# A change to a kernel

A Trainium2 kernel in Tile for eight cores. Each change is traced through the code before it is run; then its result is given, and at the end why.

## The inputs

From the reference program:

~~~python
D_MODEL = 1024
BATCH = 1
SEQ = 1024
DEPTH = 2
N_MIXERS = 2
HEAD_DIM = 64
N_ATTN_HEADS = D_MODEL // (2 * HEAD_DIM)
ATTN_QK_DIM = 2 * N_ATTN_HEADS * HEAD_DIM
ATTN_V_DIM = N_ATTN_HEADS * 2 * HEAD_DIM
NA_HEADS = D_MODEL // HEAD_DIM
GRID_W = 64
NA_KH = 8
NA_KW = 16
D_FF = 2816
CONV_W = 3
Q_BLOCK = 128
LN_EPS = 1e-5
RMS_EPS = 1e-5
kernel_name = "hybrid_diffattn_natten_convffn_deepnorm"
~~~

The reference program's inputs, by name, type and shape, before any split over the cores:

~~~text
x: bfloat16 [1, 1024, 1024]
attn_w_qkv: bfloat16 [1, 1024, 3072]
attn_w_o: bfloat16 [1, 1024, 1024]
attn_lambda: bfloat16 [1, 4, 64]
attn_subln_g: bfloat16 [1, 128]
na_w_qkv: bfloat16 [1, 1024, 3072]
na_b_qkv: bfloat16 [1, 3072]
na_rpb: bfloat16 [1, 16, 15, 31]
na_w_o: bfloat16 [1, 1024, 1024]
na_b_o: bfloat16 [1, 1024]
ffn_w_in: bfloat16 [2, 1024, 5632]
ffn_b_in: bfloat16 [2, 5632]
ffn_conv_w: bfloat16 [2, 3, 5632]
ffn_conv_b: bfloat16 [2, 5632]
ffn_w_out: bfloat16 [2, 2816, 1024]
ffn_b_out: bfloat16 [2, 1024]
ln_g: bfloat16 [2, 2, 1024]
ln_b: bfloat16 [2, 2, 1024]
~~~

## The kernel

This version passes the check below.

~~~python
import numpy as np
import ml_dtypes
from concourse import bass, mybir
from concourse.libnrt import PhysicalAddress, logical_to_physical_core_id
from concourse.replica_groups import get_dma_mask_from_physical
AX = ("core_a", "core_b", "hbm")
G8 = [list(range(8))]
BF = mybir.dt.bfloat16
F32 = mybir.dt.float32
ACTF = mybir.ActivationFunctionType
ALU = mybir.AluOpType
ENG = mybir.EngineType
ALPHA = float(4.0 ** 0.25)
LN_EPS = 1e-5
RMS_EPS = 1e-5
LAM0 = 0.2
NEG = -30000.0
def input_shard_spec():
    return {"x": (None, AX, None), "na_rpb": (None, AX, None, None)}
def _tables():
    core = np.zeros((8, 128, 8), np.float32)
    for r in range(8):
        core[r, :, 0] = -(2.0 ** -(r + 1))
        core[r, :, 1] = 0.0 if r == 0 else 1.0
        core[r, :, 2] = 0.0 if r == 7 else 1.0
        core[r, :, 3] = -1.0 if r == 0 else 0.0
        core[r, :, 4] = -1.0 if r == 7 else 0.0
        core[r, 0, 5] = -1.0
        core[r, 1, 6] = 1.0
    eye = np.eye(128, dtype=np.float32)
    sel = np.zeros((128, 2, 2, 128), np.float32)
    win = np.zeros((128, 82), np.float32)
    for h in range(2):
        for a in range(2):
            for rr in range(2):
                for c in range(32):
                    q, p = a * 32 + c, h * 64 + rr * 32 + c
                    sel[h * 64 + 63 - q, a, rr, p] = 1.0
                    s0 = min(max(q - 8, 0), 48) - a * 24
                    win[p, a * 40:a * 40 + 40] = NEG
                    win[p, a * 40 + s0:a * 40 + s0 + 16] = 0.0
                    win[p, 80] = NEG if rr else 0.0
                    win[p, 81] = 0.0 if rr else NEG
    bf = ml_dtypes.bfloat16
    return core, eye.astype(bf), sel.reshape(128, 512).astype(bf), win
def kernel(tc, ins, outs):
    nc = tc.nc
    v, s, g, pe, sp = nc.vector, nc.scalar, nc.gpsimd, nc.tensor, nc.sync
    out = outs[0]
    x = ins["x"]
    t_core, t_perm, t_sel, t_win = _tables()
    d_core = nc.inline_tensor(t_core, name="t_core")
    d_perm = nc.inline_tensor(t_perm, name="t_perm")
    d_sel = nc.inline_tensor(t_sel, name="t_sel")
    d_win = nc.inline_tensor(t_win, name="t_win")
    d_rpb = nc.dram_tensor("rpb_pad", [30, 160], BF)
    ctx = []
    def enter(cm):
        r = cm.__enter__()
        ctx.append(cm)
        return r
    enter(tc.manual_schedule())
    const = enter(tc.sbuf_pool(name="const", bufs=1))
    ring = enter(tc.sbuf_pool(name="ring", bufs=6))
    ringo = enter(tc.sbuf_pool(name="ringo", bufs=4))
    wop = enter(tc.sbuf_pool(name="wop", bufs=1))
    work = enter(tc.sbuf_pool(name="work", bufs=2))
    psum = enter(tc.psum_pool(name="psum", bufs=1))
    def PS(name):
        return psum.tile([128, 1024], F32, tag="S", name=name, offset=0, bufs=2)
    def PF(name, dt=F32):
        return psum.tile([128, 512 if dt == F32 else 1024], dt, tag="F", name=name, offset=0, bufs=4)
    def PA(name, dt=F32):
        return psum.tile([128, 512 if dt == F32 else 1024], dt, tag="A", name=name, offset=8192, bufs=2)
    def PO(name, dt=F32):
        return psum.tile([128, 512 if dt == F32 else 1024], dt, tag="O", name=name, offset=12288, bufs=2)
    def warm(rhs, n, lhs=None):
        ps = PF("warm")
        for _ in range(n):
            pe.matmul(ps[:], ident if lhs is None else lhs, rhs, start=True, stop=True)
    xrp_cm = tc.sbuf_pool(name="xr", bufs=1)
    xrp = xrp_cm.__enter__()
    perm = const.tile([128, 128], BF, name="perm")
    ident = perm[:]
    core = const.tile([128, 8], F32, name="core")
    xown = xrp.tile([128, 1024], BF, name="xown")
    wq0 = xrp.tile([128, 8, 384], BF, name="wq0")
    lamv = xrp.tile([128, 256], BF, name="lamv")
    gsub_r = xrp.tile([128, 1], BF, name="gsub_r")
    win = const.tile([128, 82], F32, name="win")
    wq1 = const.tile([128, 8, 384], BF, name="wq1")
    s.dma_start(out=xown[:], in_=x[0, :, :])
    s.dma_start(out=perm[:], in_=d_perm[:, :])
    s.dma_start(out=lamv[:], in_=ins["attn_lambda"][0:1].rearrange("o a b -> o (a b)").to_broadcast([128, 256]))
    s.dma_start(out=gsub_r[:], in_=ins["attn_subln_g"][0, :].unsqueeze(1))
    pid_sp = sp.partition_id()
    pid_g = g.partition_id()
    def ldq(dst, w, j):
        sp.dma_start(out=dst[:, :, j * 128:(j + 1) * 128],
                     in_=w[0, :, bass.ds(pid_sp * 128 + j * 1024, 128)].rearrange("(c p) n -> p c n", p=128))
    ldq(wq0, ins["attn_w_qkv"], 1)
    sp.dma_start(out=core[:], in_=d_core[bass.ds(pid_sp, 1), :, :].rearrange("o p k -> (o p) k"))
    ldq(wq0, ins["attn_w_qkv"], 0)
    s.preload_act_table_set("natural_log_exp_and_others")
    dum = work.tile([128, 512], BF, name="dum", tag="sq")
    v.memset(dum[:], 0.0)
    warm(dum[:], 6, dum[:, 0:128])
    alibi = xrp.tile([128, 1920], F32, name="alibi")
    rp = xrp.tile([30, 160], BF, name="rp")
    g.memset(rp[:], 0.0)
    g.iota(alibi[:], [[-1, 1920]], base=896, channel_multiplier=1, allow_small_or_imprecise_dtypes=True)
    g.dma_start(out=rp[:, 64:95], in_=ins["na_rpb"][0].rearrange("h r k -> (h r) k"))
    qz0 = xrp.tile([128, 2, 1024], BF, name="qz0")
    v.memset(qz0[64:128, 0, :], 0.0)
    v.memset(qz0[0:64, 1, :], 0.0)
    ones = const.tile([128, 128], BF, name="ones")
    v.memset(ones[:], 1.0 / 1024)
    onesd = const.tile([128, 128], BF, name="onesd")
    v.memset(onesd[:], 1.0 / 128)
    st = const.tile([128, 8, 130], BF, name="st", tag="st")
    v.memset(st[:, 0, 0:1], 0.0)
    v.memset(st[:, 7, 129:130], 0.0)
    epsb = const.tile([128, 1], F32, name="epsb")
    v.memset(epsb[:], LN_EPS)
    xgs0 = [xrp.tile([128, 10, 2, 128], BF, name=f"xg0{i}") for i in range(4)]
    for t in xgs0:
        v.memset(t[:, 0, :, 127:128], 0.0)
        v.memset(t[:, 9, :, 0:1], 0.0)
    mine = xrp.tile([128, 8, 128], BF, name="mine")
    for i in range(4):
        ps = (PA if i % 2 == 0 else PO)("xt", BF)
        for c in range(2):
            pe.transpose(ps[:, c * 128:(c + 1) * 128], xown[:, (i * 2 + c) * 128:(i * 2 + c + 1) * 128], ident)
        (v.tensor_copy if i % 2 == 0 else s.copy)(mine[:, i * 2:i * 2 + 2, :], ps[:, 0:256].rearrange("p (c n) -> p c n", c=2))
    def alibi_part(lo, hi):
        v.tensor_scalar(alibi[:, lo:hi], alibi[:, lo:hi], core[:, 0:1], None, op0=ALU.mult)
        v.scalar_tensor_tensor(alibi[:, lo:hi], alibi[:, lo:hi], -1.0, alibi[:, lo:hi], op0=ALU.mult, op1=ALU.min)
    lp = const.tile([128, 2, 64], F32, name="lp")
    lsum = const.tile([128, 2], F32, name="lsum")
    lexp = const.tile([128, 2], F32, name="lexp")
    rs = const.tile([128, 2], F32, name="rs")
    nlam = const.tile([128, 1], F32, name="nlam")
    sabs = const.tile([128, 1], F32, name="sabs")
    reps = const.tile([128, 1], F32, name="reps")
    gsub = const.tile([128, 1], F32, name="gsub")
    def lam_a():
        lv = lamv[:].rearrange("p (a b c) -> p a b c", a=2, b=2)
        v.tensor_tensor(lp[:], lv[:, :, 0, :], lv[:, :, 1, :], op=ALU.mult)
        v.tensor_reduce(lsum[:], lp[:], axis=mybir.AxisListType.X, op=ALU.add)
        s.activation(lexp[:], lsum[:], ACTF.Exp)
    def lam_b():
        v.scalar_tensor_tensor(nlam[:], lexp[:, 1:2], -LAM0, lexp[:, 0:1], op0=ALU.add, op1=ALU.subtract)
        v.scalar_tensor_tensor(sabs[:], nlam[:], -1.0, nlam[:], op0=ALU.mult, op1=ALU.max)
        v.tensor_scalar(sabs[:], sabs[:], 1.0, None, op0=ALU.max)
        v.reciprocal(rs[:, 0:1], sabs[:])
        v.tensor_tensor(rs[:, 1:2], rs[:, 0:1], nlam[:], op=ALU.mult)
        v.tensor_tensor(reps[:], rs[:, 0:1], rs[:, 0:1], op=ALU.mult)
        v.tensor_scalar(reps[:], reps[:], RMS_EPS, 1e-19, op0=ALU.mult, op1=ALU.max)
        v.tensor_scalar(gsub[:], gsub_r[:], 1.0 - LAM0, None, op0=ALU.mult)
    alibi_part(896, 1920)
    alibi_part(0, 896)
    lam_a()
    lam_b()
    warm(dum[:], 9, dum[:, 0:128])
    with tc.collective(replica_groups=G8, shared_outs=[t[:] for t in xgs0], sems=4) as cc:
        incs = []
        for i, t in enumerate(xgs0):
            incs.append(cc.remote_dma_broadcast_einops(t[:, 1:9], mine[:, i * 2:i * 2 + 2, :], remote_sem=cc.sems[i],
                                                       repeat="R p c n -> S p R c n"))
        for i, t in enumerate(xgs0):
            cc.wait_inc(cc.sems[i], incs[i], acquire=[t[:]])
    g.dma_start(out=d_rpb[:, :], in_=rp[:])
    g.tensor_copy(wq0[0:1, 0, 256:257], xgs0[2][0:1, 1, 0, 0:1])
    ldq(wq0, ins["attn_w_qkv"], 2)
    sp.dma_start(out=win[:], in_=d_win[:, :])
    prow = [(xrp.tile([n, 128], BF, name=f"prow{i}"), n) for i, n in enumerate((88, 88, 88, 88, 88, 91))]
    rows = "l (a b) -> (l a) b"
    sp.dma_start(out=prow[0][0][:], in_=ins["ffn_b_in"][:, :].rearrange(rows, b=128))
    sp.dma_start(out=prow[1][0][:], in_=ins["ffn_conv_b"][:, :].rearrange(rows, b=128))
    for L in range(2):
        sp.dma_start(out=prow[2 + L][0][:], in_=ins["ffn_conv_w"][L, 0:2, :].rearrange(rows, b=128))
        sp.dma_start(out=prow[4][0][L * 44:(L + 1) * 44, :], in_=ins["ffn_conv_w"][L, 2:3, :].rearrange(rows, b=128))
    p5 = prow[5][0]
    sp.dma_start(out=p5[0:32, :], in_=ins["ln_g"][:, :, :].rearrange("l t (a b) -> (l t a) b", b=128))
    sp.dma_start(out=p5[32:64, :], in_=ins["ln_b"][:, :, :].rearrange("l t (a b) -> (l t a) b", b=128))
    sp.dma_start(out=p5[64:80, :], in_=ins["ffn_b_out"][:, :].rearrange(rows, b=128))
    sp.dma_start(out=p5[80:88, :], in_=ins["na_b_o"][:, :].rearrange(rows, b=128))
    sp.dma_start(out=p5[88:91, :],
                 in_=ins["na_b_qkv"][0, :].rearrange("(j n) -> j n", j=3)[:, bass.ds(pid_sp * 128, 128)])
    wo0 = wop.tile([128, 8, 1024], BF, name="wo", tag="wo")
    sp.dma_start(out=wo0[:], in_=ins["attn_w_o"][0].rearrange("(c p) n -> p c n", p=128))
    for j in (1, 0, 2):
        ldq(wq1, ins["na_w_qkv"], j)
    wi_t, wu_t = {}, {}
    def ld_in(L, gi, gate=None):
        w = wi_t[L, gi] = ring.tile([128, 8, 512], BF, name="wf", tag="wf")
        wi = ins["ffn_w_in"][L].rearrange("(c p) n -> p c n", p=128)
        for o, f0 in ((0, 0), (256, 2816)):
            if gate is not None:
                g.tensor_copy(w[0:1, 0, o:o + 1], gate)
            sp.dma_start(out=w[:, :, o:o + 256], in_=wi[:, :, f0 + gi * 256:f0 + (gi + 1) * 256])
    def ld_out(L, gi, gate=None):
        w = wu_t[L, gi] = ringo.tile([128, 2, 1024], BF, name="wu", tag="wu")
        if gate is not None:
            g.tensor_copy(w[0:1, 0, 0:1], gate)
        sp.dma_start(out=w[:], in_=ins["ffn_w_out"][L].rearrange("(c p) n -> p c n", p=128)[:, gi * 2:gi * 2 + 2, :])
    def prefill(L, gis, gate=None):
        for gi in gis:
            if gi < 6:
                ld_in(L, gi, gate)
            if 1 <= gi <= 4:
                ld_out(L, gi - 1, gate)
    def refill(L, also=lambda i: None):
        for gi in (6, 7, 8):
            ld_in(L, gi)
        ld_out(L, 4)
        ld_in(L, 9)
        ld_out(L, 5)
        ld_in(L, 10)
        for gi in range(6, 11):
            ld_out(L, gi)
        for i in range(2):
            also(i)
    kT = xrp.tile([128, 1024], BF, name="kT")
    vv = xrp.tile([128, 8, 128], BF, name="vv")
    def xgc0(c):
        return xgs0[c // 2][:, :, c % 2, :]
    def qk_mm(ps, j, hf, cs):
        for c in cs:
            pe.matmul(ps[:], wq0[:, c, j * 128:(j + 1) * 128], xgc0(c)[:, 1 + hf * 4:5 + hf * 4, :],
                      start=c == 0, stop=c == 7, skip_group_check=True)
    def q_evac(ps, hf, engs):
        cs = slice(hf * 512, hf * 512 + 512)
        for c, e in zip(range(2), engs):
            prt = slice(c * 64, c * 64 + 64)
            if e is s:
                s.activation(qz0[prt, c, cs], ps[prt, :], ACTF.Copy, scale=0.125)
            else:
                v.tensor_scalar(qz0[prt, c, cs], ps[prt, :], 0.125, None, op0=ALU.mult)
    def v_mm(hf):
        ps = PO("vp")
        for t in range(4):
            for c in range(8):
                pe.matmul(ps[:, t * 128:(t + 1) * 128], xgc0(c)[:, 1 + hf * 4 + t, :], wq0[:, c, 256:384],
                          start=c == 0, stop=c == 7)
        return ps
    def v_evac(ps, hf):
        s.copy(vv[:, hf * 4:hf * 4 + 4, :], ps[:].rearrange("p (t n) -> p t n", t=4))
    P = const.tile([128, 536], F32, name="par")
    xr0 = const.tile([128, 8, 130], F32, name="xr0", tag="xr")
    nabt = const.tile([128, 2, 14, 40], BF, name="nabt")
    nabi = const.tile([128, 2, 9, 40], BF, name="nabi")
    par = []
    for L in range(2):
        d = dict(b_in=P[:, 44 * L:44 * L + 44], cb=P[:, 88 + 44 * L:132 + 44 * L],
                 cw0=P[:, 176 + 88 * L:220 + 88 * L], cw1=P[:, 220 + 88 * L:264 + 88 * L],
                 cw2=P[:, 352 + 44 * L:396 + 44 * L])
        for t in range(2):
            o = 440 + (L * 2 + t) * 8
            d[f"g{t}"], d[f"b{t}"] = P[:, o:o + 8], P[:, o + 32:o + 40]
        d["bo"] = P[:, 504 + 8 * L:512 + 8 * L]
        d["cbias"] = const.tile([128, 44], F32, name=f"cbias{L}")
        d["corr"] = const.tile([128, 44, 2], F32, name=f"corr{L}")
        par.append(d)
    nabo = P[:, 520:528]
    bqs = P[:, 528:531]
    def params():
        ps = PF("pp", BF)
        o = 0
        for t, n in prow:
            pe.transpose(ps[:, o:o + n], t[0:n, :], ident[0:n, 0:n])
            o += n
        v.tensor_copy(P[:, 0:531], ps[:, 0:531])
    def conv_consts(L):
        d = par[L]
        cbias, corr = d["cbias"], d["corr"]
        g.tensor_tensor(cbias[:], d["cw0"], d["cw1"], op=ALU.add)
        g.tensor_tensor(cbias[:], cbias[:], d["cw2"], op=ALU.add)
        g.tensor_tensor(cbias[:], cbias[:], d["b_in"], op=ALU.mult)
        g.tensor_tensor(cbias[:], cbias[:], d["cb"], op=ALU.add)
        g.tensor_tensor(corr[:, :, 0], d["cw0"], d["b_in"], op=ALU.mult)
        g.tensor_tensor(corr[:, :, 1], d["cw2"], d["b_in"], op=ALU.mult)
        g.tensor_scalar(corr[:, :, 0], corr[:, :, 0], core[:, 3:4], None, op0=ALU.mult)
        g.tensor_scalar(corr[:, :, 1], corr[:, :, 1], core[:, 4:5], None, op0=ALU.mult)
        if L == 0:
            g.tensor_scalar(bqs[:, 0:1], bqs[:, 0:1], 0.125, None, op0=ALU.mult)
    kps = [PA("k") for _ in range(2)]
    qps = [PO("q") for _ in range(2)]
    for pc in range(4):
        cs = range(pc * 2, pc * 2 + 2)
        for hf in range(2):
            qk_mm(kps[hf], 1, hf, cs)
        qk_mm(qps[0], 0, 0, cs)
    s.copy(kT[:, 0:512], kps[0][:])
    v.tensor_copy(kT[:, 512:1024], kps[1][:])
    q_evac(qps[0], 0, (s, v))
    qk_mm(qps[1], 0, 1, range(4))
    def xr0_parts():
        g.tensor_scalar(xr0[:, :, 1:129], mine[:], ALPHA, None, op0=ALU.mult)
        for h in range(4):
            for i, (o, col) in enumerate(((0, 127), (2, 0))):
                g.tensor_scalar(xr0[:, h * 2:h * 2 + 2, i * 129:i * 129 + 1],
                                xgs0[h][:, bass.ds(pid_g + o, 1), :, col:col + 1].rearrange("p o c n -> p (o c) n"),
                                ALPHA, None, op0=ALU.mult)
    pp, l2s, dgs, aTs, pas = {}, {}, {}, {}, {}
    po_t = {}
    sps, sss = {}, {}
    def score_mm(qt, c):
        ps = sps[qt, c] = PS("sc")
        for hf in range(2):
            pe.matmul(ps[:, hf * 512:(hf + 1) * 512], qz0[:, c, qt * 128:(qt + 1) * 128],
                      kT[:, hf * 512:(hf + 1) * 512], start=True, stop=True)
    def score_max(qt, c):
        ssb = work.tile([128, 1024], F32, name="ssb", tag="f4", bufs=3)
        nm = work.tile([128, 1], F32, name="nm", bufs=4)
        v.tensor_tensor_reduce(ssb[:], sps.pop((qt, c))[:], alibi[:, 896 - 128 * qt:1920 - 128 * qt], -1.0, 3.0e38,
                               op0=ALU.add, op1=ALU.min, accum_out=nm[:])
        sss[qt, c] = (ssb, nm)
    def score_exp(qt, c):
        if c == 0:
            l2s[qt] = work.tile([128, 2], F32, name="l2", bufs=3)
        ssb, nm = sss.pop((qt, c))
        p = work.tile([128, 1024], BF, name="p", tag="p", bufs=6)
        s.activation(p[:], ssb[:], ACTF.Exp, bias=nm[:], scale=-1.0, accum_out=l2s[qt][:, c:c + 1])
        pp[qt, c] = p
    def recips(qt):
        rc = work.tile([128, 2], F32, name="rc")
        v.reciprocal(rc[:], l2s.pop(qt)[:])
        dg = dgs[qt] = work.tile([128, 2, 128], BF, name="dg", bufs=3)
        for c in range(2):
            g.tensor_scalar(dg[:, c, :], ident, rc[:, c:c + 1], rs[:, c:c + 1], op0=ALU.mult, op1=ALU.mult)
    def recip_last(qt, c):
        if c == 0:
            dgs[qt] = work.tile([128, 2, 128], BF, name="dg", bufs=3)
        rc = work.tile([128, 1], F32, name="rc1")
        v.reciprocal(rc[:], l2s[qt][:, c:c + 1])
        (g if c == 0 else v).tensor_scalar(dgs[qt][:, c, :], ident, rc[:], rs[:, c:c + 1], op0=ALU.mult, op1=ALU.mult)
    def transp(qt, hf):
        if hf == 0:
            aTs[qt] = work.tile([128, 8, 128], BF, name="aT", tag="aT", bufs=3)
        pa = pas[qt, hf] = PA("aT")
        for k4 in range(4):
            kc = hf * 4 + k4
            for c in range(2):
                pe.matmul(pa[:, k4 * 128:(k4 + 1) * 128], pp[qt, c][:, kc * 128:(kc + 1) * 128], dgs[qt][:, c, :],
                          start=c == 0, stop=c == 1)
    def transp_c(qt, c, hf):
        if hf == 0 and c == 0:
            aTs[qt] = work.tile([128, 8, 128], BF, name="aT", tag="aT", bufs=3)
        if c == 0:
            pas[qt, hf] = PA("aT")
        for k4 in range(4):
            kc = hf * 4 + k4
            pe.matmul(pas[qt, hf][:, k4 * 128:(k4 + 1) * 128], pp[qt, c][:, kc * 128:(kc + 1) * 128], dgs[qt][:, c, :],
                      start=c == 0 and k4 == 0, stop=c == 1, skip_group_check=True)
    def evac(qt, hf, e=None):
        src = pas.pop((qt, hf))[:].rearrange("p (k n) -> p k n", k=4)
        (e or (v.tensor_copy if hf == 0 else s.copy))(aTs[qt][:, hf * 4:hf * 4 + 4, :], src)
    def av(qt):
        if qt == 7:
            po_t[3.5] = PF("oT7")
        elif qt % 2 == 0:
            po_t[qt // 2] = PO("oT")
        po = po_t[3.5 if qt == 7 else qt // 2]
        o = (qt % 2) * 128 if qt < 7 else 0
        for kc in range(8):
            pe.matmul(po[:, o:o + 128], vv[:, kc, :], aTs[qt][:, kc, :], start=kc == 0, stop=kc == 7)
    sqs, rsts = {}, {}
    def rms1a(j, n=2, o=0):
        sq = sqs[j, o] = work.tile([128, 512], BF, name="sq", tag="sq")
        s.activation(sq[:, 0:n * 128], po_t[j][:, o * 128:(o + n) * 128], ACTF.Square)
    def rms1b(j, n=2, o=0):
        pe.matmul(po_t[j][:, 256 + o * 128:256 + (o + n) * 128], onesd[:], sqs[j, o][:, 0:n * 128], start=True, stop=True)
    def rms2(j, n=2, o=0):
        rms2a(j, n, o)
        rms2b(j, n, o)
    def rms2a(j, n=2, o=0):
        rst = rsts[j, o] = work.tile([128, 256], F32, name="rst", tag="rst", bufs=3)
        s.activation(rst[:, 0:n * 128], po_t[j][:, 256 + o * 128:256 + (o + n) * 128], ACTF.Ln, bias=reps[:])
    def rms2b(j, n=2, o=0):
        rst = rsts[j, o]
        s.activation(rst[:, 0:n * 128], rst[:, 0:n * 128], ACTF.Exp, scale=-0.5)
    def rms3(j, n=2, o=0):
        t0 = int(2 * j) + o
        v.scalar_tensor_tensor(st[:, t0:t0 + n, 1:129],
                               po_t[j][:, o * 128:(o + n) * 128].rearrange("p (t n) -> p t n", t=n), gsub[:],
                               rsts[j, o][:, 0:n * 128].rearrange("p (t n) -> p t n", t=n), op0=ALU.mult, op1=ALU.mult)
    gb16 = [const.tile([128, 8, 2], BF, name=f"gb16{L}") for L in range(2)]
    wr, wc = {}, {}
    rawp, rawv, rawt = {}, {}, {}
    def raw_consts():
        for L in range(2):
            for i, k in enumerate(("g0", "b0")):
                g.tensor_copy(gb16[L][:, :, i], par[L][k])
    def raw_cols(L, gi, ps, fs=range(4)):
        w = wi_t[L, gi]
        for f in fs:
            for c in range(8):
                pe.matmul(ps[:, f * 2:f * 2 + 2], w[:, c, f * 128:(f + 1) * 128], gb16[L][:, c, :], start=c == 0, stop=c == 7)
        rawp[L, gi] = ps
    def raw_cols_out(L, gi):
        if L not in wc:
            wc[L] = const.tile([128, 2, 8], BF, name=f"wc{L}", tag="wc")
            wr[L] = const.tile([2, 2, 512], BF, name=f"wr{L}", tag="wr")
        s.copy(wc[L][:, gi, :], rawp.pop((L, gi)))
    def raw_direct(L, gi):
        ps = PF("wr")
        for c in range(8):
            pe.matmul(ps[0:2, :], gb16[L][:, c, :], wi_t[L, gi][:, c, :], start=c == 0, stop=c == 7)
        s.copy(wr[L][:, gi, :], ps[0:2, :])
    def raw_rows(L, gis):
        for gi in gis:
            ps = PF("wr")
            for f in range(4):
                pe.matmul(ps[0:2, f * 128:(f + 1) * 128], wc[L][:, gi, f * 2:f * 2 + 2], ident, start=True, stop=True)
            s.copy(wr[L][:, gi, :], ps[0:2, :])
    def raw_mm(L, gi, js, cs, sds=(0, 1)):
        w = wi_t[L, gi]
        for j in js:
            if cs[0] == 0 and sds[0] == 0:
                rawv[L, gi, j] = PF("ffr")[:].rearrange("p (a b) -> p a b", a=2)
            pv = rawv[L, gi, j]
            for sd in sds:
                for c in cs:
                    pe.matmul(pv[:, sd, 0:130], w[:, c, sd * 256 + j * 128:sd * 256 + (j + 1) * 128], rawt[L][0][:, c, :],
                              start=sd == 0 and c == 0, stop=False, skip_group_check=True)
    def raw_corr(L, gi):
        for j in range(2):
            for sd in range(2):
                pe.matmul(rawv[L, gi, j][:, sd, 0:130], wr[L][:, gi, sd * 256 + j * 128:sd * 256 + (j + 1) * 128],
                          rawt[L][1][:], start=False, stop=True, skip_group_check=True)
    vps0 = {}
    score_mm(0, 0)
    score_mm(0, 1)
    qk_mm(qps[1], 0, 1, range(4, 8))
    xr0_parts()
    vps0[0] = v_mm(0)
    for q in range(8):
        score_max(q, 0)
        if q < 7:
            score_mm(q + 1, 0)
        if q >= 1:
            recips(q - 1)
        if q >= 2:
            evac(q - 2, 1)
        if q >= 4 and q % 2 == 0:
            rms1a((q - 4) // 2)
            rms1b((q - 4) // 2)
        if q >= 5 and q % 2 == 1:
            rms2((q - 5) // 2)
        score_exp(q, 0)
        score_max(q, 1)
        if q < 7:
            score_mm(q + 1, 1)
        if q == 0:
            q_evac(qps[1], 1, (s, s))
            vps0[1] = v_mm(1)
        if q == 1:
            v_evac(vps0[0], 0)
        score_exp(q, 1)
        if q == 1:
            v_evac(vps0[1], 1)
        if q >= 2:
            evac(q - 2, 0)
        if q >= 1:
            transp(q - 1, 0)
            transp(q - 1, 1)
        if q >= 2:
            av(q - 2)
        if q >= 5 and q % 2 == 1:
            rms3((q - 5) // 2)
    kw = kT[:, 0:512]
    prefill(0, range(4))
    recip_last(7, 0)
    rms1a(2)
    evac(6, 0)
    evac(6, 1, v.tensor_copy)
    recip_last(7, 1)
    warm(kw, 1)
    transp_c(7, 0, 0)
    transp_c(7, 0, 1)
    rms1b(2)
    rms2a(2)
    transp_c(7, 1, 0)
    transp_c(7, 1, 1)
    evac(7, 0)
    params()
    raw_consts()
    av(6)
    evac(7, 1)
    rms1a(3, 1)
    rms2b(2)
    av(7)
    rms1b(3, 1)
    rms1a(3.5, 1)
    rms2a(3, 1)
    rms3(2)
    rms1b(3.5, 1)
    rms2a(3.5, 1)
    rms2b(3.5, 1)
    rms2b(3, 1)
    rms3(3.5, 1)
    rms3(3, 1)
    raw_cols(0, 1, PF("wc")[:, 0:8])
    raw_cols_out(0, 1)
    raw_direct(0, 0)
    v.tensor_copy(st[:, 1:8, 0:1], st[:, 0:7, 128:129])
    v.tensor_copy(st[:, 0:7, 129:130], st[:, 1:8, 1:2])
    hmask = core[:, 1:3].unsqueeze(1).to_broadcast([128, 8, 2])
    hgb = [const.tile([128, 2, 8, 2], F32, name=f"hgb{L}") for L in range(2)]
    def halo_consts():
        for L in range(2):
            for i, k in enumerate(("g0", "b0")):
                g.tensor_tensor(hgb[L][:, i], par[L][k].unsqueeze(2).to_broadcast([128, 8, 2]), hmask, op=ALU.mult)
    def alltoall(dst, src):
        with tc.collective(replica_groups=G8, shared_outs=[dst[:]], sems=1) as cc:
            inc = cc.remote_dma_broadcast_einops(dst[:], src[:], remote_sem=cc.sems[0], rearrange="R p S f -> S p R f")
            cc.wait_inc(cc.sems[0], inc, acquire=[dst[:]])
    def layernorm_T(banks, xr, n, gam, bet, xo, nwarm, hgb=None, table=None, raw=None, mid=None):
        zt = work.tile([128, 8, 130], BF, name="zt", tag="p", bufs=6)
        zq = work.tile([128, 8, 130], BF, name="zq", tag="p", bufs=6)
        pmt, pqt = PO("lnm"), PO("lnq") if raw is not None else PF("lnq")
        pm, pq = pmt[:, 0:n], pqt[:, 0:n]
        def stats(c0, k, which=(0, 1)):
            for i in which:
                for c in range(c0, c0 + k):
                    pe.matmul((pm, pq)[i], ones[:], (zt, zq)[i][:, c, 0:n], start=c == 0, stop=c == 7, skip_group_check=True)
        todo = []
        if raw is not None:
            zg = work.tile([128, 8, 130], BF, name="zg", tag="p", bufs=6)
            R = work.tile([2, 130], BF, name="R", bufs=1)
            rstm = work.tile([128, 130], F32, name="rstm", bufs=1)
            rawt[raw] = (zg, R, rstm)
        for i, (c0, k, emit, ps) in enumerate(banks):
            emit()
            if len(todo) > 1 and raw is not None:
                stats(*todo.pop(0))
            v.tensor_tensor(zt[:, c0:c0 + k, 0:n], ps.rearrange("p (a b) -> p a b", a=k), xr[:, c0:c0 + k, 0:n], op=ALU.add)
            if n == 128 and c0 == 6:
                v.tensor_tensor(zq[:, c0:c0 + k, 0:n], zt[:, c0:c0 + k, 0:n], zt[:, c0:c0 + k, 0:n], op=ALU.mult)
            else:
                s.activation(zq[:, c0:c0 + k, 0:n], zt[:, c0:c0 + k, 0:n], ACTF.Square)
            if raw is not None:
                for c in range(c0, c0 + k):
                    (g if c in (0, 1, 3, 5) else v).tensor_scalar(zg[:, c, :], zt[:, c, :], gam[:, c:c + 1], 1.0,
                                                                  op0=ALU.mult, op1=ALU.mult)
            todo.append((c0, k))
            if raw is None:
                stats(c0, k, (0,))
                if i > 0:
                    stats(*todo[i - 1], (1,))
        mu = work.tile([128, 130], BF, name="mu")
        m2 = work.tile([128, 130], F32, name="m2", bufs=1)
        def mean():
            s.activation(m2[:, 0:n], pm, ACTF.Square)
            s.copy(mu[:, 0:n], pm)
        if raw is None:
            mean()
            stats(*todo[-1], (1,))
            mid()
            warm(zq[:, 0:4, 0:128], nwarm)
        else:
            stats(*todo.pop(0))
            raw_mm(raw, 0, (0,), range(6), (0,))
            stats(*todo[0], which=(0,))
            raw_mm(raw, 0, (0,), range(6), (1,))
            stats(*todo[0], which=(1,))
            raw_mm(raw, 0, (0,), range(6, 8))
            raw_mm(raw, 0, (1,), range(8))
            raw_mm(raw, 1, (0,), range(8))
            mean()
        rf = work.tile([128, 130], F32, name="rstdf", bufs=1)
        rstd = work.tile([128, 130], BF, name="rstd")
        u = work.tile([128, 8, 130], BF, name="lnu", tag="f4", bufs=3)
        v.scalar_tensor_tensor(m2[:, 0:n], pq, LN_EPS, m2[:, 0:n], op0=ALU.add, op1=ALU.subtract)
        v.tensor_scalar(m2[:, 0:n], m2[:, 0:n], LN_EPS, None, op0=ALU.max)
        s.activation(rf[:, 0:n], m2[:, 0:n], ACTF.Ln)
        s.activation(rstd[:, 0:n], rf[:, 0:n], ACTF.Exp, scale=-0.5)
        if raw is not None:
            rm = work.tile([2, 130], F32, name="rm", bufs=1)
            sdv = work.tile([2, 130], F32, name="sdv", bufs=1)
            s.activation(sdv[:], rf[0:2, :], ACTF.Exp, scale=0.5)
            s.activation(rstm[:], rf[:], ACTF.Exp, scale=-0.5)
            g.tensor_scalar(rm[:], mu[0:2, :], core[0:2, 5:6], None, op0=ALU.mult)
        if table is not None:
            s.preload_act_table_set(table)
        if n == 130:
            ub = work.tile([128, 8, 2], F32, name="uhb")
            mh, rh = (t[:, 0:130:129].unsqueeze(1).to_broadcast([128, 8, 2]) for t in (mu, rstd))
            g.tensor_tensor(ub[:], zt[:, :, 0:130:129], mh, op=ALU.subtract)
            g.tensor_tensor(ub[:], ub[:], hgb[:, 0], op=ALU.mult)
            g.tensor_tensor(ub[:], ub[:], rh, op=ALU.mult)
            g.tensor_tensor(xo[:, :, 0:130:129], ub[:], hgb[:, 1], op=ALU.add)
        v.tensor_tensor(u[:, :, 0:n], zt[:, :, 0:n], mu[:, 0:n].unsqueeze(1).to_broadcast([128, 8, n]), op=ALU.subtract)
        ci = slice(1, 129) if n == 130 else slice(0, 128)
        def affine(c):
            w = ws[c // 4][:, c % 4]
            if c in ((1, 3, 6) if table is None else (6, 7)):
                s.activation(xo[:, c, ci], w, ACTF.Identity, bias=bet[:, c:c + 1], scale=gam[:, c:c + 1])
            else:
                e = g if table is not None and c in (2, 3, 4) else v
                e.tensor_scalar(xo[:, c, ci], w, gam[:, c:c + 1], bet[:, c:c + 1], op0=ALU.mult, op1=ALU.add)
        ws = []
        for h in range(2):
            w = work.tile([128, 4, 128], BF, name="lnw", tag="aT", bufs=3)
            ws.append(w)
            for a, b in ((0, 1), (1, 4)) if n == 128 and h == 0 else ((0, 4),):
                v.tensor_tensor(w[:, a:b], u[:, h * 4 + a:h * 4 + b, ci],
                                rstd[:, ci].unsqueeze(1).to_broadcast([128, b - a, 128]), op=ALU.mult)
                if b == 1:
                    affine(0)
            if h == 0 and raw is not None:
                v.scalar_tensor_tensor(R[:], sdv[:], core[0:2, 6:7], rm[:], op0=ALU.mult, op1=ALU.add)
                g.tensor_tensor(rstm[:, 0:130:129], rstm[:, 0:130:129], core[:, 1:3], op=ALU.mult)
        for c in range(1 if n == 128 else 0, 8):
            affine(c)
    def oproj_ln(rcv, wo, xr, gam, bet, xo, nwarm, hgb, raw):
        banks = []
        tiles = [PA("wo"), PA("wo"), PF("wo2"), PF("wo3")]
        for ps, ms in zip(tiles, ((0, 1, 2), (3, 4, 5), (6,), (7,))):
            def emit(ms=ms, ps=ps):
                for i, m in enumerate(ms):
                    for r in range(8):
                        pe.matmul(ps[:, i * 130:(i + 1) * 130], wo[:, r, m * 128:(m + 1) * 128], rcv[:, r, :],
                                  start=r == 0, stop=r == 7)
            banks.append((ms[0], len(ms), emit, ps[:, 0:len(ms) * 130]))
        layernorm_T(banks, xr, 130, gam, bet, xo, nwarm, hgb, "gelu_and_others", raw)
    def ffn(L, xs, wout, extra):
        p = par[L]
        act = const.tile([128, 22, 128], BF, name="act", tag="act")
        corr = p["corr"][:].rearrange("p (s t) c -> p s t c", s=2)
        ys, hrs = {}, {}
        def raw_out(gi):
            r = []
            for j in range(2):
                hr = work.tile([128, 2, 130], F32, name="hr", tag="f4", bufs=3)
                v.tensor_tensor(hr[:], rawv.pop((L, gi, j))[:, :, 0:130],
                                rawt[L][2][:].unsqueeze(1).to_broadcast([128, 2, 130]), op=ALU.mult)
                r.append(hr)
            return r
        def w_in(gi):
            w = wi_t[L, gi]
            y = ys[gi] = work.tile([128, 2, 2, 128], F32, name="y", tag="p", bufs=6)
            pvs = hrs.pop(gi, [])
            if gi == 0:
                raw_corr(L, 0)
                raw_mm(L, 1, (1,), range(8))
                pvs = raw_out(0)
                raw_corr(L, 1)
            for j in range(2 if gi >= 2 else 0):
                ps = PF("ff")
                pv = ps[:].rearrange("p (a b) -> p a b", a=2)
                pvs.append(pv)
                for sd in range(2):
                    for c in range(8):
                        pe.matmul(pv[:, sd, 0:130], w[:, c, sd * 256 + j * 128:sd * 256 + (j + 1) * 128], xs[:, c, :],
                                  start=c == 0, stop=c == 7)
            for j, pv in enumerate(pvs):
                if j == 1 and gi >= 5:
                    gelu(gi - 1)
                    gate(gi - 1, g)
                for sd in range(2):
                    ft = sd * 22 + gi * 2 + j
                    s.activation(y[:, sd, j, :], pv[:, sd, 1:129], ACTF.Identity, bias=p["cbias"][:, ft:ft + 1],
                                 scale=p["cw1"][:, ft:ft + 1])
                if j == 1 and 1 <= gi < 5:
                    gelu(gi - 1)
                    gate(gi - 1, g)
                for tap, o in (("cw0", 0), ("cw2", 2)):
                    for sd in range(2):
                        ft = sd * 22 + gi * 2 + j
                        if gi == 0 and j == 1 and sd == 0:
                            tp = work.tile([128, 128], F32, name="tp", tag="sq")
                            g.tensor_scalar(tp[:], pv[:, sd, o:o + 128], p[tap][:, ft:ft + 1], 1.0, op0=ALU.mult, op1=ALU.mult)
                            g.tensor_tensor(y[:, sd, j, :], y[:, sd, j, :], tp[:], op=ALU.add)
                            continue
                        v.scalar_tensor_tensor(y[:, sd, j, :], pv[:, sd, o:o + 128], p[tap][:, ft:ft + 1], y[:, sd, j, :],
                                               op0=ALU.mult, op1=ALU.add)
                if gi == 0 and j == 0:
                    hrs[1] = raw_out(1)
            yc = y[:, :, :, 0:128:127]
            (v if gi == 10 else g).tensor_tensor(yc, yc, corr[:, :, gi * 2:gi * 2 + 2, :], op=ALU.add)
        def gelu(gi):
            gg = ggs[gi] = work.tile([128, 2, 128], F32, name="gg")
            s.activation(gg[:], ys[gi][:, 1], ACTF.Gelu)
        def gate(gi, e):
            e.tensor_tensor(act[:, gi * 2:gi * 2 + 2, :], ys.pop(gi)[:, 0], ggs.pop(gi)[:], op=ALU.mult)
        ggs = {}
        for gi in range(11):
            w_in(gi)
            if gi >= 3:
                wout(gi - 3, act)
            extra(gi)
        wout(8, act)
        wout(9, act)
        gelu(10)
        gate(10, v)
        wout(10, act)
    rcv = const.tile([128, 8, 130], BF, name="rcv", tag="rcv")
    alltoall(rcv, st)
    raw_rows(0, (1,))
    halo_consts()
    conv_consts(0)
    prefill(0, (4, 5), gate=rcv[0:1, 0, 0:1])
    xrp_cm.__exit__(None, None, None)
    nap_cm = tc.sbuf_pool(name="na", bufs=1)
    nap = nap_cm.__enter__()
    xs = const.tile([128, 8, 130], BF, name="xs", tag="xs")
    oproj_ln(rcv, wo0, xr0, par[0]["g0"], par[0]["b0"], xs, 10, hgb[0], 0)
    sel = nap.tile([128, 512], BF, name="sel")
    sp.dma_start(out=sel[:], in_=d_sel[:, :])
    brev = nap.tile([128, 15, 64], BF, name="brev")
    for h in range(2):
        src = d_rpb[h * 15:(h + 1) * 15, :]
        sp.dma_start(out=brev[h * 64:(h + 1) * 64, :, :],
                     in_=bass.AP(tensor=src.tensor, offset=src.offset + 16, ap=[[1, 64], [160, 15], [1, 64]]))
    wo1 = wop.tile([128, 8, 1024], BF, name="wo", tag="wo")
    def ld_wo1(i):
        sp.dma_start(out=wo1[:, i * 2:i * 2 + 2, :],
                     in_=ins["na_w_o"][0].rearrange("(c p) n -> p c n", p=128)[:, i * 2:i * 2 + 2, :])
    refill(0, ld_wo1)
    xr1 = const.tile([128, 8, 128], F32, name="xr1", tag="xr")
    qz = nap.tile([128, 16, 128], BF, name="qz")
    pbuf = [[nap.tile([128, 10, 64], BF, name=f"np{a}{i}") for i in range(3)] for a in range(2)]
    PC = ((0, 1), (1, 2), (2, 4), (4, 6), (6, 8))
    xgs = [nap.tile([128, 10, hi - lo, 128], BF, name=f"xg{lo}") for lo, hi in PC]
    def extra0(gi):
        if gi < 8:
            g.tensor_scalar(xr1[:, gi, :], xs[:, gi, 1:129], ALPHA, par[0]["bo"][:, gi:gi + 1], op0=ALU.mult, op1=ALU.add)
        if gi == 10:
            conv_consts(1)
        if gi in (4, 5, 6):
            for t in (pbuf[0][gi - 4], pbuf[1][gi - 4]):
                g.memset(t[:], 0.0)
        if gi == 8:
            g.memset(qz[0:64, :, 64:128], 0.0)
        if gi == 9:
            g.memset(qz[64:128, :, 0:64], 0.0)
            for t in xgs:
                g.memset(t[:, 0, :, 127:128], 0.0)
                g.memset(t[:, 9, :, 0:1], 0.0)
    MC = ((0, 3), (3, 6), (6, 8))
    pa2 = [(PO if i == 0 else PA)("fo")[:, 0:(hi - lo) * 128] for i, (lo, hi) in enumerate(MC)]
    def wout0(gi, act):
        w = wu_t[0, gi]
        for (lo, hi), pa in zip(MC, pa2):
            for k in range(2):
                f = gi * 2 + k
                for m in range(lo, hi):
                    pe.matmul(pa[:, (m - lo) * 128:(m - lo + 1) * 128], w[:, k, m * 128:(m + 1) * 128], act[:, f, :],
                              start=(f == 0 and m == lo), stop=f == 21, skip_group_check=True)
    nabp = {}
    def na_bias_mm():
        for a, hf in ((0, 0), (0, 1), (1, 0), (1, 1)):
            pb = nabp[a, hf] = (PF if hf == 0 else PA)("nab")
            for rr in range(2):
                pe.matmul(pb[:, 0:280], sel[:, (a * 2 + rr) * 128:(a * 2 + rr + 1) * 128],
                          brev[:, hf * 7 + 1 - rr:hf * 7 + 8 - rr, a * 24:a * 24 + 40], start=rr == 0, stop=rr == 1)
    def na_bias(a, hf):
        v.tensor_tensor(nabt[:, a, hf * 7:hf * 7 + 7, :], nabp[a, hf][:, 0:280].rearrange("p (r k) -> p r k", k=40),
                        win[:, a * 40:a * 40 + 40].unsqueeze(1).to_broadcast([128, 7, 40]), op=ALU.add)
    def na_bias_inner(a):
        g.tensor_copy(nabi[:, a, 1:8, :], nabt[:, a, 3:10, :])
        for i, x in ((0, 2), (8, 10)):
            g.tensor_scalar(nabi[:, a, i, :], nabt[:, a, x, :], win[:, 80 + i // 8:81 + i // 8], None, op0=ALU.add)
    ffn(0, xs, wout0, extra0)
    s.preload_act_table_set("natural_log_exp_and_others")
    x2 = const.tile([128, 8, 128], BF, name="x2")
    layernorm_T([(lo, hi - lo, lambda: None, pa) for (lo, hi), pa in zip(MC, pa2)], xr1, 128,
                par[0]["g1"], par[0]["b1"], x2, 4, mid=na_bias_mm)
    for a, hf in ((0, 0), (0, 1), (1, 0), (1, 1)):
        na_bias(a, hf)
    with tc.collective(replica_groups=G8, shared_outs=[t[:] for t in xgs], sems=5) as cc:
        incs = []
        for i, t in enumerate(xgs):
            incs.append(cc.remote_dma_broadcast_einops(t[:, 1:9], x2[:, PC[i][0]:PC[i][1], :], remote_sem=cc.sems[i],
                                                       repeat="R p c n -> S p R c n"))
        for i, t in enumerate(xgs):
            cc.wait_inc(cc.sems[i], incs[i], acquire=[t[:]])
    for i in (2, 3):
        g.tensor_copy(wo1[0:1, i * 2, 0:1], xgs[4][0:1, 1, 0, 0:1])
    prefill(1, range(3), gate=xgs[4][0:1, 1, 0, 0:1])
    for i in (2, 3):
        ld_wo1(i)
    prefill(1, (3,), gate=xgs[4][0:1, 1, 0, 0:1])
    na_bias_inner(0)
    na_bias_inner(1)
    def xgc(c):
        i = max(k for k in range(5) if PC[k][0] <= c)
        return xgs[i][:, :, c - PC[i][0], :]
    xr2 = nap.tile([128, 8, 130], F32, name="xr2")
    def resid(c):
        g.tensor_scalar(xr2[:, c, 1:129], x2[:, c, :], ALPHA, nabo[:, c:c + 1], op0=ALU.mult, op1=ALU.add)
    def resid_halo(h):
        c0, c1 = PC[h]
        for i, (o, col) in enumerate(((0, 127), (2, 0))):
            dst = xr2[:, c0:c1, i * 129:i * 129 + 1]
            g.tensor_scalar(dst, xgs[h][:, bass.ds(pid_g + o, 1), :, col:col + 1].rearrange("p o c n -> p (o c) n"),
                            ALPHA, None, op0=ALU.mult)
            g.tensor_tensor(dst, dst, nabo[:, c0:c1].unsqueeze(2), op=ALU.add)
    k2 = nap.tile([128, 1024], BF, name="k2")
    v2 = nap.tile([128, 8, 128], BF, name="v2")
    kps, qps = [PF("k1") for _ in range(2)], [PF("q1"), PA("q1")]
    vps = [PO("v1") for _ in range(2)]
    def qk1(ps, j, hf, cs):
        for c in cs:
            lhs, mov = wq1[:, c, j * 128:(j + 1) * 128], xgc(c)[:, 1 + hf * 4:5 + hf * 4, :]
            if j == 0:
                mov = mov.rearrange("p t (rr a c) -> p a t rr c", rr=2, a=2)
                for a in range(2):
                    pe.matmul(ps[:, a * 256:(a + 1) * 256], lhs, mov[:, a], start=c == 0 and a == 0, stop=c == 7,
                              skip_group_check=True)
            else:
                pe.matmul(ps[:], lhs, mov, start=c == 0, stop=c == 7, skip_group_check=True)
    def v1(h, cs):
        for t in range(h * 4, h * 4 + 4):
            for c in cs:
                pe.matmul(vps[h][:, (t % 4) * 128:(t % 4 + 1) * 128], xgc(c)[:, 1 + t, :], wq1[:, c, 256:384],
                          start=c == 0 and t % 4 == 0, stop=c == 7, skip_group_check=True)
    for pc in range(5):
        cs = range(*PC[pc])
        qk1(qps[0], 0, 0, cs)
        for hf in range(2):
            qk1(kps[hf], 1, hf, cs)
        qk1(qps[1], 0, 1, cs)
        if pc < 4:
            for h in range(2):
                v1(h, cs)
    def q1_evac(e, h, hf):
        prt = slice(h * 64, h * 64 + 64)
        dst, src = qz[prt, hf * 8:hf * 8 + 8, prt], qps[hf][prt, :].rearrange("p (r q) -> p r q", q=64)
        if e is s:
            s.activation(dst, src, ACTF.Identity, bias=bqs[prt, 0:1], scale=0.125)
        else:
            v.tensor_scalar(dst, src, 0.125, bqs[prt, 0:1], op0=ALU.mult, op1=ALU.add)
    def v1_evac(e, h):
        e(v2[:, h * 4:h * 4 + 4, :], vps[h][:].rearrange("p (t n) -> p t n", t=4))
    q1_evac(s, 0, 0)
    q1_evac(s, 1, 0)
    v.tensor_scalar(k2[:, 0:512], kps[0][:], bqs[:, 1:2], None, op0=ALU.add)
    s.activation(k2[:, 512:1024], kps[1][:], ACTF.Identity, bias=bqs[:, 1:2])
    st1 = const.tile([128, 8, 130], BF, name="st1", tag="st")
    nas, npa, npT, pn = {}, {}, {}, {}
    NEV_ACT = (14,)
    def geo(t):
        j, a = t // 2, t % 2
        s0 = min(max(2 * j - 4, 0), 8)
        return j, a, s0, 9 if 2 <= j <= 5 else 8
    nps, nss = {}, {}
    def nscore_mm(t):
        j, a, s0, n = geo(t)
        ps = nps[t] = PF("ns")
        pe.matmul(ps[:, 0:n * 40], qz[:, (j // 4) * 8 + a * 4 + j % 4, :],
                  k2[:].rearrange("p (r c) -> p r c", c=64)[:, s0:s0 + n, a * 24:a * 24 + 40], start=True, stop=True)
    def nscore_max(t):
        j, a, s0, n = geo(t)
        ssb = work.tile([128, 360], F32, name="nssb", tag="f4", bufs=3)
        nm = work.tile([128, 1], F32, name="nm", bufs=4)
        x = s0 - 2 * j + 6
        tab = nabi[:, a] if n == 9 else nabt[:, a, x:x + 8, :]
        v.tensor_tensor_reduce(ssb[:, 0:n * 40], nps.pop(t)[:, 0:n * 40], tab.rearrange("p a b -> p (a b)"), -1.0, 3.0e38,
                               op0=ALU.add, op1=ALU.min, accum_out=nm[:])
        nss[t] = (ssb, nm)
    def nscore_exp(r):
        ssb, nm = nss.pop(r)
        j, a, s0, n = geo(r)
        pt = pbuf[a][j % 3]
        l1 = work.tile([128, 1], F32, name="l1", bufs=3)
        s.activation(pt[:, 0:n, a * 24:a * 24 + 40], ssb[:, 0:n * 40].rearrange("p (r c) -> p r c", c=40), ACTF.Exp,
                     bias=nm[:], scale=-1.0, accum_out=l1[:])
        nas[r] = (pt, l1)
    def nrecip(r):
        rc = work.tile([128, 1], F32, name="nrc")
        v.reciprocal(rc[:], nas[r][1][:])
        j, a, s0, n = geo(r)
        p = nas[r][0][:, 0:n, a * 24:a * 24 + 40]
        if r < 14:
            g.tensor_scalar(p, p, rc[:], 1.0, op0=ALU.mult, op1=ALU.mult)
        else:
            v.tensor_scalar(p, p, rc[:], None, op0=ALU.mult)
    def ntransp(r):
        pa = npa[r] = PA("npT", BF)
        for k in range((geo(r)[3] + 1) // 2):
            pe.transpose(pa[:, k * 128:(k + 1) * 128], nas[r][0][:, 2 * k:2 * k + 2, :], ident)
    def nevac(r):
        t = npT[r] = work.tile([128, 5, 128], BF, name="npTs", tag="aT", bufs=3)
        m = (geo(r)[3] + 1) // 2
        (s.copy if r in NEV_ACT else v.tensor_copy)(t[:, 0:m], npa[r][:, 0:m * 128].rearrange("p (a b) -> p a b", b=128))
    def nav(r):
        r2, rr, s0, n = geo(r)
        if rr == 0 or r == 15:
            pn[r2, rr] = PO("no")
        po = pn[r2, rr if r == 15 else 0][:, rr * 128:(rr + 1) * 128]
        m = (n + 1) // 2
        for k in range(m):
            pe.matmul(po, v2[:, s0 // 2 + k, :], npT[r][:, k, :], start=k == 0, stop=k == m - 1, skip_group_check=True)
    def nout(r2):
        pov = pn[r2, 0][:, 0:256].rearrange("p (a h r q) -> p h r a q", a=2, h=2, r=2)
        for h in range(2):
            prt = slice(h * 64, h * 64 + 64)
            dst = st1[prt, r2, 1:129].rearrange("p (r a q) -> p r a q", r=2, a=2)
            if r2 != 5:
                s.activation(dst, pov[prt, h], ACTF.Identity, bias=bqs[prt, 2:3])
            else:
                v.tensor_scalar(dst, pov[prt, h], bqs[prt, 2:3], None, op0=ALU.add)
    def nout_row(r, e):
        rr = r % 2
        po = pn[r // 2, rr]
        for h in range(2):
            prt = slice(h * 64, h * 64 + 64)
            dst = st1[prt, r // 2, 1:129].rearrange("p (r a q) -> p r a q", r=2, a=2)[:, :, rr, :]
            src = po[prt, rr * 128 + h * 64:rr * 128 + h * 64 + 64].rearrange("p (r q) -> p r q", r=2)
            if e is s:
                s.activation(dst, src, ACTF.Identity, bias=bqs[prt, 2:3])
            else:
                v.tensor_scalar(dst, src, bqs[prt, 2:3], None, op0=ALU.add)
    for h in range(5):
        resid_halo(h)
    nscore_mm(0)
    nscore_mm(1)
    for r in range(16):
        if r + 2 < 16:
            nscore_mm(r + 2)
        nscore_max(r)
        nscore_exp(r)
        if r == 0:
            for h in range(2):
                v1(h, (6, 7))
        if r in (1, 2):
            q1_evac(s, r - 1, 1)
            v1_evac(v.tensor_copy, r - 1)
        if r >= 3:
            nevac(r - 3)
        if r >= 1:
            nrecip(r - 1)
        if 5 <= r <= 12:
            resid(r - 5)
        if r >= 6 and r % 2 == 0:
            nout((r - 6) // 2)
        if r >= 2:
            ntransp(r - 2)
        if r >= 4:
            nav(r - 4)
        if r == 11:
            s.copy(wc[1][:, 1, 4:8], rawp.pop((1, 1))[:, 4:8])
        if r == 9:
            wc[1] = const.tile([128, 2, 8], BF, name="wc1", tag="wc")
            wr[1] = const.tile([2, 2, 512], BF, name="wr1", tag="wr")
            s.copy(wc[1][:, 1, 0:4], rawp.pop((1, 1))[:, 0:4])
        if r in (8, 10):
            raw_cols(1, 1, pn[(r - 4) // 2, 0][:, 256:264], range(r - 8, r - 6))
        if r == 13:
            v.memset(st1[:, 0, 0:1], 0.0)
            v.memset(st1[:, 7, 129:130], 0.0)
    nevac(13)
    nrecip(15)
    nout(5)
    ntransp(14)
    nav(12)
    nav(13)
    nevac(14)
    ntransp(15)
    nout(6)
    nav(14)
    nevac(15)
    nout_row(14, s)
    nav(15)
    nout_row(15, v)
    raw_rows(1, (1,))
    raw_direct(1, 0)
    v.tensor_copy(st1[:, 1:8, 0:1], st1[:, 0:7, 128:129])
    v.tensor_copy(st1[:, 0:7, 129:130], st1[:, 1:8, 1:2])
    rcv1 = const.tile([128, 8, 130], BF, name="rcv1", tag="rcv")
    alltoall(rcv1, st1)
    prefill(1, (4, 5), gate=rcv1[0:1, 0, 0:1])
    xs1 = const.tile([128, 8, 130], BF, name="xs", tag="xs")
    oproj_ln(rcv1, wo1, xr2, par[1]["g0"], par[1]["b0"], xs1, 10, hgb[1], 1)
    nap_cm.__exit__(None, None, None)
    fin = enter(tc.sbuf_pool(name="fin", bufs=1))
    gbr = fin.tile([128, 2, 1024], BF, name="gbr")
    sp.dma_start(out=gbr[:, 0, :], in_=ins["ln_g"][1, 1:2, :].to_broadcast([128, 1024]))
    sp.dma_start(out=gbr[:, 1, :], in_=ins["ln_b"][1, 1:2, :].to_broadcast([128, 1024]))
    refill(1)
    yg = fin.tile([128, 7, 1024], BF, name="yg")
    xb = fin.tile([128, 8, 128], BF, name="xb")
    def extra1(gi):
        if gi < 8:
            g.tensor_scalar(xb[:, gi, :], xs1[:, gi, 1:129], ALPHA, par[1]["bo"][:, gi:gi + 1], op0=ALU.mult, op1=ALU.add)
        if gi < 7:
            g.memset(yg[:, gi, :], 0.0)
    pf = [(PA if i < 2 else PO)("fo1")[:, 0:256] for i in range(4)]
    def resid1(i):
        for c in (2 * i, 2 * i + 1):
            pe.matmul(pf[i][:, c % 2 * 128:(c % 2 + 1) * 128], xb[:, c, :], ident, start=False, stop=False,
                      skip_group_check=True)
    def wout1(gi, act):
        w = wu_t[1, gi]
        for i in range(4):
            for k in range(2):
                f = gi * 2 + k
                pe.matmul(pf[i], act[:, f, :], w[:, k, i * 256:(i + 1) * 256], start=f == 0, stop=f == 21,
                          skip_group_check=True)
            if gi == 10 and i < 2:
                resid1(i + 2)
        if gi == 9:
            resid1(0)
            resid1(1)
    ffn(1, xs1, wout1, extra1)
    s.preload_act_table_set("natural_log_exp_and_others")
    bn = fin.tile([128, 4, 6], F32, name="bn")
    mv = fin.tile([128, 2], F32, name="mv")
    rstd = fin.tile([128, 1], F32, name="rstd1")
    nb = fin.tile([128, 1], F32, name="nb1")
    zc = fin.tile([128, 512], F32, name="zc")
    yo = fin.tile([128, 1024], BF, name="yo")
    for i in range(4):
        v.bn_stats(bn[:, i, :], pf[i])
    v.bn_aggr(mv[:], bn[:])
    cols = [slice(i * 256, i * 256 + 256) for i in range(4)]
    gm, bt = gbr[:, 0, :], gbr[:, 1, :]
    def centre(i):
        v.scalar_tensor_tensor(zc[:, cols[i]], pf[i], mv[:, 0:1], gm[:, cols[i]], op0=ALU.subtract, op1=ALU.mult)
    def scale(i):
        v.scalar_tensor_tensor(yo[:, cols[i]], zc[:, cols[i]], rstd[:], bt[:, cols[i]], op0=ALU.mult, op1=ALU.add)
    s.activation(rstd[:], mv[:, 1:2], ACTF.Ln, bias=epsb[:])
    s.activation(rstd[:], rstd[:], ACTF.Exp, scale=-0.5)
    centre(0)
    scale(0)
    centre(1)
    v.scalar_tensor_tensor(nb[:], mv[:, 0:1], -1.0, rstd[:], op0=ALU.mult, op1=ALU.mult)
    scale(1)
    for i in (2, 3):
        s.activation(yo[:, cols[i]], pf[i], ACTF.Identity, bias=nb[:], scale=rstd[:])
    for i in (2, 3):
        v.tensor_tensor(yo[:, cols[i]], yo[:, cols[i]], gm[:, cols[i]], op=ALU.mult)
        v.tensor_tensor(yo[:, cols[i]], yo[:, cols[i]], bt[:, cols[i]], op=ALU.add)
    with tc.collective(replica_groups=G8, shared_outs=[yg[:]], sems=4) as cc:
        for arm in tc.SwitchCoreId([ENG.Pool], n=128):
            me, r = int(arm) % 128, arm.logical % 8
            root = arm.logical - r
            if r != 0:
                phys = logical_to_physical_core_id(root)
                pa = PhysicalAddress.from_phys(phys)
                for hf, sl in enumerate(cols):
                    cc.remote_dma(yg[:, r - 1, sl], yo[:, sl], remote_sem=cc.sems[hf], pid=pa.pnc,
                                  routing_id=pa.rid, dma_engine_mask=get_dma_mask_from_physical(me, phys))
            else:
                cc.wait_entry_barrier(synchronizes=[yg[:]])
                tot = sum(bin(get_dma_mask_from_physical(logical_to_physical_core_id(root + q), me)).count("1")
                          for q in range(1, 8))
                for hf, sl in enumerate(cols):
                    cc.wait_inc(cc.sems[hf], tot, acquire=[yg[:, :, sl]])
    for sl in cols:
        s.dma_start(out=out[0, 0:128, sl], in_=yo[:, sl])
    with tc.If(pid_sp == 0):
        for sl in cols:
            sp.dma_start(out=out[0, 128:1024, sl].rearrange("(r p) f -> p r f", r=7, p=128), in_=yg[:, :, sl])
    for cm in reversed(ctx):
        cm.__exit__(None, None, None)
~~~

## The check

Each version is built for the chip and then run in the instruction-level simulator with its race detector on. The run must end, and the outputs must be finite and agree with the reference within bounds. A version can fail by a data race, a semaphore race, a deadlock, NaN or inf, wrong values, a read of memory that it has not written, or a refusal by the build. The simulator fills memory that was never written with NaN and refuses most reads of bytes that still belong to an earlier tile. Tile gives a tile its slot at its first write; tiles of one tag take their slots in the order in which the code first writes them, while other ready work may be reordered; a deadlock over slots is found when the kernel is built. The race detector takes semaphore waits and drains, with what follows from them, as order. Queue order serves between TensorE's matmuls and transposes, except in the row-tile case below; on another engine it does not order a compute instruction's write after an earlier compute instruction's read, whatever the distance. It also counts as data races, when nothing orders them, two engines on one PSUM bank and 32-partition quadrant, reads included; two matmuls from different row tiles of one tiling mode into one bank and quadrant; and two Pool instructions in which different Q7 cores both read or both write the same 16 partitions, the cores being counted from each operand's start partition. A wait on an engine's compute instruction covers its earlier compute instructions. Most reads of SBUF or PSUM bytes last written under another tensor's name are refused, padding included.

## Change 1, to the kernel above

~~~diff
--- before.py
+++ after.py
@@ -870,14 +870,9 @@
                      bias=nm[:], scale=-1.0, accum_out=l1[:])
         nas[r] = (pt, l1)
     def nrecip(r):
-        rc = work.tile([128, 1], F32, name="nrc")
-        v.reciprocal(rc[:], nas[r][1][:])
         j, a, s0, n = geo(r)
-        p = nas[r][0][:, 0:n, a * 24:a * 24 + 40]
-        if r < 14:
-            g.tensor_scalar(p, p, rc[:], 1.0, op0=ALU.mult, op1=ALU.mult)
-        else:
-            v.tensor_scalar(p, p, rc[:], None, op0=ALU.mult)
+        p, l1 = nas[r][0][:, 0:n, a * 24:a * 24 + 40], nas[r][1]
+        (g if r < 14 else v).tensor_scalar(p, p, l1[:], 1.0, op0=ALU.divide, op1=ALU.mult)
     def ntransp(r):
         pa = npa[r] = PA("npT", BF)
         for k in range((geo(r)[3] + 1) // 2):
~~~

### Trace

1. The diff has one hunk, in `nrecip`.
   - Removed: the tag `nrc` (a [128,1] F32 tile in `work`, 2 slots), its `v.reciprocal`, and the two multiply branches.
   - Added: one `tensor_scalar` on `g` for r < 14 and on `v` for r = 14, 15. It reads `p` (BF, SBUF) and `l1` (F32 [128,1], SBUF) and writes `p` in place, with op0 divide and op1 mult by 1.0.
   - No PSUM bank, semaphore, index or tile shape changes.

2. Are the names and bytes written before they are read? `nscore_exp(r)` runs `s.activation(pt[:, 0:n, ...], ..., accum_out=l1[:])` and then `nas[r] = (pt, l1)`. So `nas[r][0]` is the pbuf tile and `nas[r][1]` is `l1`, as the new tuple unpacks them.
   - r=0: nscore_exp(0) comes in trip 0 and `nrecip(r - 1)` in trip 1.
   - r=7: exp in trip 7, divide in trip 8.
   - r=15: exp in trip 15, and `nrecip(15)` follows the loop after `nevac(13)`.

   The accumulator fills all 128 partitions, because the activation covers all 128. No unwritten byte is read.

3. Does the reader of `l1` moving from VectorE to Pool break its slots? The tag has `bufs=3`. Tile 0 takes slot 0, tile 1 slot 1, tile 2 slot 2, and tile 3 wants slot 0 at nscore_exp(3).
   - The last reader of tile 0 is now Pool's divide, written in trip 1. Tile 3's first write in trip 3 waits for that divide, which itself waits only on exp(0).
   - In the middle, tile 10 reuses tile 7's slot, read in trip 8 and rewritten in trip 10.
   - At the end, tile 15 reuses tile 12's slot, whose read is in trip 13.

   Every release is written before the write that needs it, so no cycle forms. Tile tracks the new Pool read as an access and generates its semaphores.

4. Is `p` still ordered? The exp on ScalarE writes the window, Pool rewrites it, and `pe.transpose(..., nas[r][0][:, 2 * k:2 * k + 2, :], ident)` reads it in `ntransp(r)`, one trip after `nrecip(r)`.
   - Pool once waited on VectorE's reciprocal, which had waited on exp. It now depends on exp directly through both `p` and `l1`.
   - pbuf `[a][j % 3]` is shared by r and r+6. exp(6) in trip 6 comes after ntransp(0) in trip 2, and Tile keeps that write behind the read.

   The lost VectorE hop carried no other hand-written wait, since none is written here.

5. Could two Pool instructions clash across Q7 cores? `p` and `l1` start at partition 0 and span 128, so core k stays on partitions 16k to 16k+15. Within the loop the neighbours on that queue are `resid(r - 5)`, on `xr2`, `x2` and `nabo` at the same start partition. For r = 14 and 15 the VectorE operands all start in quadrant 0. The accumulator `l1` comes from ScalarE, and Tile waits across engines for it.

6. Are the operands legal? Everything is in SBUF, so the ban on Pool touching PSUM is not met. A [P,1] F32 pointer scalar beside a BF stream is fine on VectorE, where the Trainium skill's VectorE page lets a scalar be read at its own dtype. The other scalar is an immediate, so no second pointer dtype must match. The Pool form, pointer plus 1.0, has the operand shape of the removed call.

   Is divide itself allowed as op0? The Trainium skill describes hardware divide ALU operations (DIV_START/DIVIDE) on VectorE for reciprocal. It does not say whether `tensor_scalar` accepts divide, on VectorE or on Pool. No printed line settles this, so it stays the open risk of a build refusal.

7. Are the values right? By default tensor_scalar computes in op scalar, so the result is p / l1 and then times 1.0. Reversed operands would need a reverse flag, and none is set.
   - `l1` sums exp(nm - ssb), where nm is the minimum of the negated scores, so its largest term is 1 and l1 ≥ 1. Division by zero cannot arise.
   - The result is rounded to BF once, as before, and differs only by an fp32 rounding.
   - Columns outside the 40-wide window keep the zeros from `g.memset`. For n = 8 after n = 9 on the same pbuf, row 8 is beyond the four transposed pairs, as m = (8+1)//2 = 4 covers rows 0 to 7.

8. Space shrinks by the `nrc` tag. The PSUM banks of `npT` and `no` are untouched.

9. The finding is that dataflow, slots and arithmetic hold. The riskiest new access is Pool's read of `l1`, closed by `nas[r] = (pt, l1)` one trip earlier and by Tile's tracking over `bufs=3`. What remains is whether the build takes divide in tensor_scalar on both engines. No printed rule refuses it, so the forecast is a pass, with a build refusal as the main alternative.

Verdict before the run: it passes the check (chance of passing: 62 in 100).

### Result

The version was refused by the build.

~~~text
AssertionError: tensor_scalar on nc.gpsimd: op0=divide and op1=mult must each be one of bypass, add, subtract, mult, max, min, is_equal, is_gt, is_ge, is_le, is_lt, the Pool engine's TENSOR_SCALAR op set (neuron-cc: NCC_IXCG966 "Instruction engine check failed (Pool)"; a bit-vector op pair is a Vector-engine-only form there, NCC_IBIR766). not_equal and the bit-vector ops run on nc.vector.tensor_scalar; divide, pow, mod and abs_max on neither engine's tensor_scalar
~~~

## Why change 1 failed

Another version passed the same check. Against the failing version:

~~~diff
--- before.py
+++ after.py
@@ -446,8 +446,8 @@
         if q >= 4 and q % 2 == 0:
             rms1a((q - 4) // 2)
             rms1b((q - 4) // 2)
-        if q >= 5 and q % 2 == 1:
-            rms2((q - 5) // 2)
+        if q == 5:
+            rms2(0)
         score_exp(q, 0)
         score_max(q, 1)
         if q < 7:
@@ -467,15 +467,17 @@
             transp(q - 1, 1)
         if q >= 2:
             av(q - 2)
-        if q >= 5 and q % 2 == 1:
-            rms3((q - 5) // 2)
+        if q == 5:
+            rms3(0)
     kw = kT[:, 0:512]
     prefill(0, range(4))
     recip_last(7, 0)
+    rms2(1)
     rms1a(2)
     evac(6, 0)
     evac(6, 1, v.tensor_copy)
     recip_last(7, 1)
+    rms3(1)
     warm(kw, 1)
     transp_c(7, 0, 0)
     transp_c(7, 0, 1)
@@ -870,9 +872,14 @@
                      bias=nm[:], scale=-1.0, accum_out=l1[:])
         nas[r] = (pt, l1)
     def nrecip(r):
+        rc = work.tile([128, 1], F32, name="nrc")
+        v.reciprocal(rc[:], nas[r][1][:])
         j, a, s0, n = geo(r)
-        p, l1 = nas[r][0][:, 0:n, a * 24:a * 24 + 40], nas[r][1]
-        (g if r < 14 else v).tensor_scalar(p, p, l1[:], 1.0, op0=ALU.divide, op1=ALU.mult)
+        p = nas[r][0][:, 0:n, a * 24:a * 24 + 40]
+        if r < 14:
+            g.tensor_scalar(p, p, rc[:], 1.0, op0=ALU.mult, op1=ALU.mult)
+        else:
+            v.tensor_scalar(p, p, rc[:], None, op0=ALU.mult)
     def ntransp(r):
         pa = npa[r] = PA("npT", BF)
         for k in range((geo(r)[3] + 1) // 2):
~~~

The message refuses `tensor_scalar on nc.gpsimd` with `op0=divide and op1=mult`. It comes from the one call that the change wrote: `(g if r < 14 else v).tensor_scalar(p, p, l1[:], 1.0, op0=ALU.divide, op1=ALU.mult)`. The build makes instructions in the order the code writes them. The first call is `nrecip(0)`, in trip r = 1 of the 16-trip loop, where 0 < 14 selects `g`. So the first instruction that the new `nrecip` makes is already outside the Pool engine's op set.

Moving the work to VectorE would not help: the message says that `divide` runs on "neither engine's tensor_scalar". The calls `nrecip(14)` and `nrecip(15)`, on `v`, would meet the same rule (not run). The rule comes from the message.

Only the third hunk of the repair bears on this. It restores `v.reciprocal(rc[:], nas[r][1][:])` and then multiplies by `rc[:]` with `op0=ALU.mult`, which is in the set. That cures the fault, since the unsupported operation is gone and the quotient is formed as a reciprocal and a product.

On a chip. The build refuses this version, so no program exists and nothing reaches a chip.

The trace in hindsight. Step 9 went wrong. Step 6 asked whether divide is "allowed as op0", wrote that "No printed line settles this", and left it as a risk; step 9 then forecast a pass because "No printed rule refuses it". Finding no rule was taken as consent.

The skill's DIV_START and DIVIDE belong to the program of `Reciprocal` on VectorE.

The printed code pointed the other way. Every division by a softmax sum, in `recips`, `recip_last` and the old `nrecip`, is written as `v.reciprocal` followed by a multiply, and no call uses `ALU.divide`. That is a strong hint, though not proof; the rule itself is in the message.

The steps on slots, ordering and values were not reached by the build, so the result does not test them.

To carry over. When a change gives `tensor_scalar` an ALU op that no other call in the kernel uses, check that op against the set of each engine the call can run on; `divide` is in neither Pool's nor VectorE's, so a quotient there has to be formed another way, as here with `v.reciprocal` and a multiply.
